# A change to a kernel

A Trainium2 kernel in raw Bass. Each change is traced through the code before it is run; then its result is given, and at the end why.

## The inputs

From the reference program:

~~~python
D_MODEL = 1024
BATCH = 1
SEQ = 256
DEPTH = 2
N_MIXERS = 3
BLOCK = 128
RMS_EPS = 1e-6
SWA_HEADS = 16
SWA_KV_HEADS = 2
SWA_HEAD_DIM = 64
SWA_WINDOW = 128
REL_BUCKETS = 32
REL_MAX_DIST = 128
SB_HEADS = 16
SB_HEAD_DIM = 64
MLA_HEADS = 16
MLA_NOPE_DIM = 64
MLA_ROPE_DIM = 32
MLA_V_DIM = 64
MLA_Q_RANK = 384
MLA_KV_RANK = 256
ROPE_THETA = 10000.0
FFN_DIM = 2816
N_EXPERTS = 8
TOP_K = 2
EXPERT_DIM = 3584
kernel_name = 'hybrid_swa_stickbreak_mla_moe_trunk'
_drawn_inputs = setup_inputs
def setup_inputs(seed: int = 0) -> dict:
    key = jax.random.key(seed)
    ks = jax.random.split(key, 24)
    f32 = jnp.float32
    nA, nB, nC = _n_layers_of(0), _n_layers_of(1), _n_layers_of(2)
    n_dense, n_moe = len(range(0, DEPTH, 2)), len(range(1, DEPTH, 2))
    def w(k, shape, fan_in):
        return jax.random.normal(k, shape, f32) * (fan_in ** -0.5)
    def gain(k, shape):
        return 1.0 + 0.02 * jax.random.normal(k, shape, f32)
    qkv_a = (SWA_HEADS + 2 * SWA_KV_HEADS) * SWA_HEAD_DIM
    mla_down = MLA_Q_RANK + MLA_KV_RANK + MLA_ROPE_DIM
    return {
        'x': jax.random.normal(ks[0], (BATCH, SEQ, D_MODEL), f32),
        'rel_bias': 0.5 * jax.random.normal(ks[1], (REL_BUCKETS, SWA_HEADS), f32),
        'attn_norm': gain(ks[2], (DEPTH, D_MODEL)),
        'ffn_norm': gain(ks[3], (DEPTH, D_MODEL)),
        'final_norm': gain(ks[4], (D_MODEL,)),
        'swa_w_qkv': w(ks[5], (nA, D_MODEL, qkv_a), D_MODEL),
        'swa_b_qkv': 0.02 * jax.random.normal(ks[6], (nA, qkv_a), f32),
        'swa_sinks': 0.5 * jax.random.normal(ks[7], (nA, SWA_HEADS), f32),
        'swa_w_o': w(ks[8], (nA, SWA_HEADS * SWA_HEAD_DIM, D_MODEL), SWA_HEADS * SWA_HEAD_DIM),
        'sb_w_qkv': w(ks[9], (nB, D_MODEL, 3 * SB_HEADS * SB_HEAD_DIM), D_MODEL),
        'sb_w_o': w(ks[10], (nB, SB_HEADS * SB_HEAD_DIM, D_MODEL), SB_HEADS * SB_HEAD_DIM),
        'mla_w_down': w(ks[11], (nC, D_MODEL, mla_down), D_MODEL),
        'mla_q_norm': gain(ks[12], (nC, MLA_Q_RANK)),
        'mla_w_uq': w(ks[13], (nC, MLA_Q_RANK, MLA_HEADS * (MLA_NOPE_DIM + MLA_ROPE_DIM)), MLA_Q_RANK),
        'mla_kv_norm': gain(ks[14], (nC, MLA_KV_RANK)),
        'mla_w_ukv': w(ks[15], (nC, MLA_KV_RANK, MLA_HEADS * (MLA_NOPE_DIM + MLA_V_DIM)), MLA_KV_RANK),
        'mla_w_o': w(ks[16], (nC, MLA_HEADS * MLA_V_DIM, D_MODEL), MLA_HEADS * MLA_V_DIM),
        'ffn_w_gate': w(ks[17], (n_dense, D_MODEL, FFN_DIM), D_MODEL),
        'ffn_w_up': w(ks[18], (n_dense, D_MODEL, FFN_DIM), D_MODEL),
        'ffn_w_down': w(ks[19], (n_dense, FFN_DIM, D_MODEL), FFN_DIM),
        'moe_router': w(ks[20], (n_moe, D_MODEL, N_EXPERTS), D_MODEL),
        'moe_w_gate': w(ks[21], (n_moe, N_EXPERTS, D_MODEL, EXPERT_DIM), D_MODEL),
        'moe_w_up': w(ks[22], (n_moe, N_EXPERTS, D_MODEL, EXPERT_DIM), D_MODEL),
        'moe_w_down': w(ks[23], (n_moe, N_EXPERTS, EXPERT_DIM, D_MODEL), EXPERT_DIM),
    }
def setup_inputs(seed=0):
    import zlib
    import numpy as np
    out = dict(_drawn_inputs(seed))
    spreads = {}
    factors = {'final_norm': 2.872, 'swa_sinks': 5.349}
    for name, (base, spread) in spreads.items():
        noise = np.random.default_rng([zlib.crc32(name.encode()), seed]).standard_normal(out[name].shape)
        drawn = base * np.exp(spread * noise) if base else spread * noise
        out[name] = __import__('jax').numpy.asarray(drawn.astype(out[name].dtype))
    for name, factor in factors.items():
        out[name] = (out[name] * factor).astype(out[name].dtype)
    return out
~~~

## The kernel

This version passes the check below. Parts that the changes do not touch are left out, as marked.

~~~python
from contextlib import ExitStack
import numpy as np
import concourse.bass as bass
from concourse import mybir
F32 = mybir.dt.float32
F32R = mybir.dt.float32r
I32 = mybir.dt.int32
ALU = mybir.AluOpType
ACT = mybir.ActivationFunctionType
AX = mybir.AxisListType
P = 128
SEQ, D = 256, 1024
TB = SEQ // P
DT = D // P
HALF = 512
DH = D // HALF
H, HD = 16, 64
FT = H * HD // P
KV = 2
WINDOW = 128
GROUP = 4
BUCKETS, MAX_DIST = 32, 128
FFN = 2816
FFN_TILES = FFN // P
E, EDIM = 8, 3584
BLOCKS = EDIM // HALF
BT = HALF // P
CAP = P
PASSES = -(-SEQ // CAP)
EPS = 1e-6
SCALE = HD ** -0.5
MASKED = -1e30
SOFT_TOP = 30.0
NORMS = [("attn_norm", 0), ("ffn_norm", 0), ("attn_norm", 1), ("ffn_norm", 1), ("final_norm", None)]
NORM_ORDER = [(tb, dh) for dh in range(DH) for tb in range(TB)]
HALF_T = DT // 2
RAW = 7
SPLIT = 3
FFN_BLOCKS = -(-FFN_TILES // BT)
def block_order(blocks):
    order = []
    for b in range(blocks):
        order += [("gate", b), ("up", b)] + ([("down", b - 1)] if b else [])
    return order + [("down", blocks - 1)]
def unit_ends():
    ends, at = [], {}
    def add(name, *keys):
        at[name] = len(ends)
        ends.extend(keys)
# ... lines 50 to 68 left out
ENDS, AT = unit_ends()
N_MOE = AT["moe"]
MOE_UNITS = len(ENDS) - N_MOE
assert MOE_UNITS % RAW == 0 and MOE_UNITS % SPLIT == 0
COUNTED = np.cumsum([key is None for key in ENDS]).tolist()
MOE_COUNTED = COUNTED[-1] - COUNTED[N_MOE - 1]
def end(name):
    n = AT[name]
    later = [v for v in list(AT.values()) + [len(ENDS)] if v > n]
    return min(later) - 1
C_IDENT, C_TRI, C_BEFORE, C_FLIP, C_IOTA = 0, P, 2 * P, 3 * P, 4 * P
C_DESC = C_IOTA + CAP
C_COLS = C_DESC + E
def constants():
    c = np.zeros((P, C_COLS), np.float32)
    i, j = np.arange(P)[:, None], np.arange(P)[None, :]
    c[:, C_IDENT:C_IDENT + P] = i == j
    c[:, C_TRI:C_TRI + P] = -(i >= j).astype(np.float32)
    c[:, C_BEFORE:C_BEFORE + P] = i < j
    c[:, C_FLIP:C_FLIP + P] = i + j == P - 1
    c[:, C_IOTA:C_IOTA + CAP] = np.arange(CAP)
    c[:, C_DESC:C_DESC + E] = E - np.arange(E)
    return c
def bucket_rows():
    dist = (-np.arange(2 * WINDOW)) % WINDOW
    exact = BUCKETS // 2
    far = np.maximum(dist, 1).astype(np.float32)
    large = exact + (np.log(far / np.float32(exact)) / np.float32(np.log(MAX_DIST / exact))
                     * np.float32(BUCKETS - exact)).astype(np.int32)
    bucket = np.where(dist < exact, dist, np.minimum(large, BUCKETS - 1))
    return (np.arange(BUCKETS)[:, None] == bucket[None, :]).astype(np.float32)
class Uses:
    def __init__(self):
        self.at, self.fills, self.frees, self.next = {}, [0] * 8, [0] * 8, 0
    def use(self, key, bank=None, counted=True):
        if bank is None:
            bank = self.next
            self.next = (bank + 1) % 8
        self.at[key] = (bank, self.fills[bank], self.frees[bank])
        self.fills[bank] += 1
        self.frees[bank] += counted
LAST = H // GROUP - 1
SWA_STEPS = ([("scores", 0), ("scores", 1)]
# ... lines 112 to 115 left out
def plan():
    u = Uses()
    u.use("bias rows")
    def transposed(name):
        for j in range(4):
            u.use((name, j))
    transposed("hT0")
    u.use("biases")
    for j in range(FT // 2):
        u.use(("q", j))
        if j == 3:
            for n in range(4):
                u.use(("toeplitz", n))
    u.use("k")
    u.use("v")
    for step, g in SWA_STEPS:
        if step == "scores":
            for half in range(2):
                u.use(("s1", g, half))
                u.use(("s0", g, half))
        elif step == "transpose":
            for t in range(3):
                u.use(("pT", g, t))
        elif step == "values":
            u.use(("oT0", g), u.at[("oT0", g - 1)][0] if g == H // GROUP - 1 else None)
        else:
            for tb in range(TB):
# ... lines 143 to 190 left out
USES, FILLS, FREES = plan()
IN_LOOP = {"g", "u", "y", "gates", "gather", "scatter", "hidT"}
def looped(key):
    return (key if isinstance(key, str) else key[0]) in IN_LOOP
class Steps:
    def __init__(self, engine, sem):
        self.engine, self.sem, self.n, self.i, self.each = engine, sem, 0, None, 0
    def mark(self, instruction):
        instruction.then_inc(self.sem, 1)
        self.n += 1
    def settle(self):
        self.engine.wait_ge(self.sem, self.n if self.i is None else self.i * self.each + self.n)
    def loop(self, i, each):
        self.i, self.each, self.start = i, each, self.n
    def end(self):
        assert self.n - self.start == self.each, (self.n - self.start, self.each)
def build(nc, a):
    ctx = ExitStack()
    with ctx:
        def sb(name, shape, dt=F32):
            return ctx.enter_context(nc.sbuf_tensor(name, shape, dt))
        def sem(name):
            return ctx.enter_context(nc.semaphore(name))
# ... lines 214 to 222 left out
        work = sb("work", [P, 4608])
# ... lines 224 to 238 left out
        v_swa = sb("v_swa", [P, TB, KV * HD])
# ... lines 240 to 245 left out
        rstd = sb("rstd", [P, TB])
        peak = sb("peak", [P, 3, TB, GROUP])
        shift = sb("shift", [P, 3, TB, GROUP])
        sink_gap = sb("sink_gap", [P, 3, TB, GROUP])
        sink_exp = sb("sink_exp", [P, 3, TB, GROUP])
        row_sum = sb("row_sum", [P, 3, TB, GROUP])
        total = sb("total", [P, 3, TB, GROUP])
        inverse = sb("inverse", [P, 3, TB, GROUP])
        route = sb("route", [P, 12, TB, E])
        picks = sb("picks", [P, 12, TB])
# ... lines 256 to 259 left out
        ccol = sb("ccol", [P, TB, 1])
        n_items = sb("n_items", [P, 1], I32)
        ident = consts[:, C_IDENT:C_IDENT + P]
        tri = consts[:, C_TRI:C_TRI + P]
        before = consts[:, C_BEFORE:C_BEFORE + P]
        flip = consts[:, C_FLIP:C_FLIP + P]
        iota = consts[:, C_IOTA:C_IOTA + CAP]
        desc = consts[:, C_DESC:C_DESC + E]
        bias_mask = kv_area[:, :].rearrange("p (h k) -> p h k", h=H)
        toeplitz = work[:, 0:H * WINDOW].rearrange("p (h k) -> p h k", h=H)
        onehot = qT[0:BUCKETS, 0, 0:2 * WINDOW]
        hankel = kv_area[:, 0:H * WINDOW]
        bias_rows = work[0:H, H * WINDOW:H * WINDOW + 2 * WINDOW]
        w0 = 3 * P * GROUP
        score = [area.rearrange("p (a k) -> p a k", a=GROUP) for area in
                 (work[:, 0:w0], work[:, w0:2 * w0], h[:, :, :].rearrange("p t d -> p (t d)")[:, 0:w0])]
        probT = work[:, 2 * w0:3 * w0].rearrange("p (a c k) -> p a c k", a=GROUP, c=3)
        probs = work[:, 2 * w0:3 * w0]
        kT = kv_area[:, 0:2048].rearrange("p (t s) -> p t s", t=FT)
        v_sb = kv_area[:, 2048:4096].rearrange("p (t s) -> p t s", t=TB)
        soft = [work[:, n * 768:(n + 1) * 768].rearrange("p (a k) -> p a k", a=2) for n in range(2)]
        fail = [work[:, (2 + n) * 768:(3 + n) * 768].rearrange("p (a k) -> p a k", a=2) for n in range(2)]
        stick = [work[:, (4 + n) * 768:(5 + n) * 768].rearrange("p (a k) -> p a k", a=2) for n in range(2)]
        f_silu = work[:, 0:2 * HALF]
        f_prod = work[:, 2 * HALF:4 * HALF]
        routed = qT
        logits_by_expert = work[0:E, 0:SEQ]
        e_silu = [work[0:CAP, n * HALF:(n + 1) * HALF] for n in range(2)]
        e_prod = [work[0:CAP, (2 + n) * HALF:(3 + n) * HALF] for n in range(2)]
        gathered_high = inT_high[:, 0:DT * CAP // SEQ, :].rearrange("p t (c s) -> p (t c) s", s=CAP)
        gathered_low = inT_low[:, 0:DT * CAP // SEQ, :].rearrange("p t (c s) -> p (t c) s", s=CAP)
        w0 = 4 * HALF
        place = work[:, w0:w0 + TB * CAP].rearrange("p (t s) -> p t s", t=TB)
        w0 += TB * CAP
        weighted = work[:, w0:w0 + TB * CAP].rearrange("p (t s) -> p t s", t=TB)
        w0 += TB * CAP
        gates = work[0:CAP, w0:w0 + SEQ]
        y_sb = qT[0:CAP, 0:D // SEQ, :].rearrange("p t s -> p (t s)")
        bank = ctx.enter_context(nc.psum_tensor("bank", [P, 8, HALF], F32))
        bias_dram = nc.dram_tensor("bias_dram", [H, 2 * WINDOW], F32)
# ... lines 300 to 318 left out
        hankel_loaded = sem("hankel_loaded")
        bias_ready = sem("bias_ready")
# ... lines 321 to 345 left out
        stored = sem("stored")
        def begin(pe, key, i=None):
            b, _, n = USES[key]
            if looped(key):
                pe.wait_ge(psum_free[b], i * FREES[b] + n)
            elif n > 0:
                pe.wait_ge(psum_free[b], n)
            return bank[:, b, :]
        def filled(ins, key):
            ins.then_inc(psum_full[USES[key][0]], 1)
        def full(eng, key, i=None):
            b, n, _ = USES[key]
            eng.wait_ge(psum_full[b], i * FILLS[b] + (n + 1) if looped(key) else n + 1)
            return bank[:, b, :]
        def freed(ins, key):
            ins.then_inc(psum_free[USES[key][0]], 1)
        def taken(eng, key, i=None):
            b, _, n = USES[key]
            eng.wait_ge(psum_free[b], i * FREES[b] + (n + 1) if looped(key) else n + 1)
        def used(eng, n, i=None):
            key = ENDS[n]
            if key is not None:
                full(eng, key, i)
            elif n < N_MOE:
                eng.wait_ge(units_used, COUNTED[n])
            else:
                eng.wait_ge(units_used, i * MOE_COUNTED + COUNTED[n])
        def through(n, i):
            return n + 1 if i is None else i * MOE_UNITS + (n + 1)
# ... lines 375 to 378 left out
        def make_high(act, n, i=None):
            r = n % RAW
            value = 16 * (n // RAW + 1)
            act.wait_ge(raw_full[r], value if i is None else i * (16 * MOE_UNITS // RAW) + value)
            if n >= SPLIT:
                used(act, n - SPLIT, i)
            c = narrow.get(n, HALF)
            nc.scalar.copy(high[n % SPLIT][:, :, 0:c], raw[r][:, :, 0:c]).then_inc(high_done, 1)
        def make_low(dve, n, i=None):
            dve.wait_ge(high_done, through(n, i))
            c = narrow.get(n, HALF)
            nc.vector.tensor_tensor(low[n % SPLIT][:, :, 0:c], raw[n % RAW][:, :, 0:c],
                                    high[n % SPLIT][:, :, 0:c].bitcast(F32), ALU.subtract).then_inc(low_done, 1)
        def hidden(b):
            if b < FFN_BLOCKS - 1:
                return hid_high[:, :], hid_low[:, :]
            return [t[:, 0:HALF // SEQ, :].rearrange("p t s -> p (t s)") for t in (inT_high, inT_low)]
        def by_rows(slot):
            return slot[:, :, :].rearrange("p (t c) n -> p t (c n)", c=DH)
        def probabilities(engine, g):
            s = score[g % 3]
            for tb, c0, c1 in ((1, 0, 2 * P), (0, 2 * P, 3 * P)):
                inv = inverse[:, g % 3, tb, :].unsqueeze(2).to_broadcast([P, GROUP, c1 - c0])
                ins = engine.tensor_tensor(s[:, :, c0:c1], s[:, :, c0:c1], inv, ALU.mult)
            ins.then_inc(probs_ready[g], 1)
        block = ctx.enter_context(nc.Block())
        @block.sync
        def _(sp):
# ... lines 407 to 409 left out
            def load(n, dst, src, i=None):
                if i is not None or n >= RAW:
                    sp.wait_ge(low_done, through(n - RAW, i))
                sp.dma_start(dst, src).then_inc(raw_full[n % RAW], 16)
            def columns(n, w, c0, c1, i=None):
                for k in range(2):
                    r0 = k * HALF_T * P
                    load(n + k, raw[(n + k) % RAW][:, :, 0:c1 - c0],
                         w[r0:r0 + HALF_T * P, c0:c1].rearrange("(t p) n -> p t n", p=P), i)
            def quarters(n, w, c0):
                for k in range(2):
                    for dh in range(DH):
                        m, r0, lo = n + DH * k + dh, k * HALF_T * P, c0 + dh * HALF
                        load(m, raw[m % RAW][:, :, :],
                             w[r0:r0 + HALF_T * P, lo:lo + HALF].rearrange("(t p) n -> p t n", p=P))
            def rows(n, w, r0, r1, i=None):
                for k in range((r1 - r0) // (2 * P)):
                    lo = r0 + 2 * k * P
                    load(n + k, by_rows(raw[(n + k) % RAW]), w[lo:lo + 2 * P, :].rearrange("(t p) n -> p t n", p=P), i)
            w = a["swa_w_qkv"][0]
            for n in range(3):
                columns(AT["qkv0"] + 2 * n, w, n * HALF, min((n + 1) * HALF, w.shape[1]))
                if n == 0:
                    sp.dma_start(bias_tiles[:, :], a["swa_b_qkv"][0, 0:(H + KV) * HD].rearrange("(t p) -> t p", p=P)).then_inc(biases_loaded, 16)
                    sp.dma_start(v_bias[:, :], a["swa_b_qkv"][:, (H + KV) * HD:]).then_inc(small_loaded, 16)
                    sp.dma_start(sinks[:, :], a["swa_sinks"].to_broadcast([P, H])).then_inc(small_loaded, 16)
                    sp.dma_start(router[:, :, :], a["moe_router"][0].rearrange("(t p) e -> p t e", p=P)).then_inc(small_loaded, 16)
# ... lines 437 to 444 left out
            def expert_loads(e, i):
                for kind, b in block_order(BLOCKS):
                    lo, hi = b * HALF, (b + 1) * HALF
                    whole = a["moe_w_" + kind][0]
                    if kind == "down":
                        rows(AT[("moe", kind, b)], whole[bass.ds(e, 1), lo:hi, :].rearrange("o f d -> (o f) d"), 0, HALF, i)
                    else:
                        columns(AT[("moe", kind, b)], whole[bass.ds(e, 1), :, lo:hi].rearrange("o d f -> (o d) f"), 0, HALF, i)
# ... lines 453 to 460 left out
            for tb in range(TB):
                for dh in range(DH):
                    sp.wait_ge(h_ready, TB * DH * (len(NORMS) - 1) + tb * DH + dh + 1)
                    cols = slice(dh * HALF, (dh + 1) * HALF)
                    sp.dma_start(a["out"][0, tb * P:(tb + 1) * P, cols], h[:, tb, cols]).then_inc(stored, 16)
            sp.wait_ge(stored, 16 * TB * DH)
        @block.gpsimd
        def _(pool):
            nc.gpsimd.memset(eps[:, :], EPS).then_inc(eps_set, 1)
            nc.gpsimd.memset(ones[:, :], 1.0).then_inc(ones_set, 1)
            nc.gpsimd.memset(minus_ones[:, :], -1.0).then_inc(ones_set, 1)
            for n in range(4):
                taken(pool, ("toeplitz", n))
            nc.gpsimd.affine_select(out=bias_mask[:, :, WINDOW:2 * WINDOW], in_=toeplitz, compare_op=ALU.is_ge,
                                    fill=MASKED, base=0, pattern=[[0, H], [-1, WINDOW]],
                                    channel_multiplier=1).then_inc(bias_ready, 1)
            nc.gpsimd.affine_select(out=bias_mask[:, :, 0:WINDOW], in_=toeplitz, compare_op=ALU.is_gt,
                                    fill=MASKED, base=0, pattern=[[0, H], [1, WINDOW]],
                                    channel_multiplier=-1).then_inc(bias_ready, 1)
            for g in range(1, LAST):
                pool.wait_ge(inverse_ready, g + 1)
                probabilities(nc.gpsimd, g)
        @block.scalar
        def _(act):
            def load_gain(k):
                name, layer = NORMS[k]
                row = a[name].rearrange("(o d) -> o d", o=1) if layer is None else a[name][layer:layer + 1]
                act.wait_ge(h_ready, TB * DH * k)
                act.dma_start(gain_row[:, :], row.to_broadcast([P, D])).then_inc(gain_loaded, 16)
# ... lines 490 to 493 left out
            def added(name):
                return lambda tb, dh: taken(act, (name, dh, tb))
            highs = [0]
            def split_to(n):
                while highs[0] <= n:
                    make_high(act, highs[0])
                    highs[0] += 1
            def norm(k, wait_for_x):
                nc.scalar.preload_act_table(ACT.Sqrt)
                def squares(tb, dh):
                    wait_for_x(tb, dh)
                    cols = slice(dh * HALF, (dh + 1) * HALF)
                    nc.scalar.activation(h[:, tb, cols], x[:, tb, cols], ACT.Square,
                                         accum_out=sumsq[:, tb, dh:dh + 1]).then_inc(sumsq_ready, 1)
                def square_root(tb):
                    act.wait_ge(total_sq_ready, TB * k + tb + 1)
                    nc.scalar.activation(root[:, tb:tb + 1], total_sq[:, tb:tb + 1], ACT.Sqrt, scale=1.0 / D,
                                         bias=eps[:, :]).then_inc(root_ready, 1)
# ... lines 512 to 516 left out
            def input_part_high(name, j):
                b = full(act, (name, j))
                nc.scalar.copy(inT_high[:, 2 * j:2 * j + 2, :].rearrange("p t s -> p (t s)"), b).then_inc(input_high_ready, 1)
            def input_high(name):
                for j in range(4):
                    input_part_high(name, j)
            act.wait_ge(eps_set, 1)
            norm(0, lambda tb, dh: act.wait_ge(x_loaded[tb], 16))
            b = full(act, "bias rows")
            freed(nc.scalar.copy(bias_rows, b[0:H, 0:2 * WINDOW]), "bias rows")
            taken(act, "bias rows")
            act.dma_start(bias_dram.ap(), bias_rows).then_inc(rows_stored, 16)
            split_to(0)
            input_high("hT0")
            split_to(1)
            act.wait_ge(rows_stored, 16)
            act.dma_start(hankel.rearrange("p (h k) -> p h k", h=H),
                          bass.AP(bias_dram, 1, [[1, P], [2 * WINDOW, H], [1, WINDOW]])).then_inc(hankel_loaded, 16)
            load_gain(1)
            split_to(AT["qkv0"] + 2 + SPLIT)
            for n in range(4):
                b = full(act, ("toeplitz", n))
                freed(nc.scalar.copy(work[:, n * HALF:(n + 1) * HALF], b), ("toeplitz", n))
            split_to(end("qkv0") + 2)
            b = full(act, "v")
            freed(nc.scalar.copy(v_swa[:, :, :].rearrange("p t s -> p (t s)"), b[:, 0:TB * KV * HD]), "v")
            split_to(end("qkv0") + SPLIT)
            for g in range(H // GROUP + 3):
                if g < H // GROUP:
                    s, m = score[g % 3], g % 3
                    act.wait_ge(max_ready, g + 1)
                    for n in range(GROUP):
                        for tb, c0, c1 in ((1, 0, 2 * P), (0, 2 * P, 3 * P)):
                            nc.scalar.activation(s[:, n, c0:c1], s[:, n, c0:c1], ACT.Exp,
                                                 bias=shift[:, m, tb, n:n + 1],
                                                 accum_out=row_sum[:, m, tb, n:n + 1])
                    nc.scalar.activation(sink_exp[:, m, :, :], sink_gap[:, m, :, :], ACT.Exp).then_inc(exp_done, 1)
                if g >= 3:
                    input_part_high("oT0", g - 3)
                if 2 <= g < H // GROUP + 2:
                    for t in range(3):
                        b = full(act, ("pT", g - 2, t))
                        freed(nc.scalar.copy(probs[:, t * HALF:(t + 1) * HALF], b), ("pT", g - 2, t))
                if g == H // GROUP + 1:
                    split_to(AT["wo0"] + SPLIT)
            split_to(end("wo0") + SPLIT - 1)
            norm(1, added("wo0"))
            split_to(end("wo0") + SPLIT)
            input_high("hT1")
            load_gain(2)
            def ffn_high(b):
                cols = 2 * HALF if b < FFN_BLOCKS - 1 else HALF
                for c in range(cols // HALF):
                    taken(act, ("fu", b, c))
                if b == FFN_BLOCKS - 1:
                    full(act, ("fu", b, 0))
                elif b >= 1:
                    used(act, end(("ffn", "down", b - 1)))
                nc.scalar.copy(hidden(b)[0], f_prod[:, 0:cols]).then_inc(f_high_ready, 1)
            for kind, b in block_order(FFN_BLOCKS):
                split_to(end(("ffn", kind, b)) + SPLIT - 1)
                if kind == "gate":
                    for c in range(2 if b < FFN_BLOCKS - 1 else 1):
                        p = full(act, ("fg", b, c))
                        freed(nc.scalar.activation(f_silu[:, c * HALF:(c + 1) * HALF], p, ACT.Silu), ("fg", b, c))
                elif kind == "up" and b in (0, FFN_BLOCKS - 1):
                    ffn_high(b)
# ... lines 584 to 595 left out
            def log_one_plus_exp(b):
                act.wait_ge(clamped_ready, b + 1)
                steps.mark(nc.scalar.activation(soft[b % 2], soft[b % 2], ACT.Exp))
                steps.settle()
                nc.scalar.activation(soft[b % 2], soft[b % 2], ACT.Ln, bias=1.0).then_inc(soft_ready, 1)
# ... lines 601 to 628 left out
            def gathered_part(name, q, i=None):
                b = full(act, (name, q), i)
                nc.scalar.copy(gathered_high[:, 4 * q:4 * q + 4, :],
                               b.rearrange("p (t s) -> p t s", t=4)).then_inc(gathered_high_ready, 1)
            def item(i, last):
                def hidden_high(b):
                    p = full(act, ("hidT", b), i)
                    nc.scalar.copy(hid_high[:, 0:HALF], p).then_inc(input_high_ready, 1)
                done = [SPLIT]
                def split_to(n):
                    while done[0] <= (min(n, MOE_UNITS - 1) if last else n):
                        make_high(act, N_MOE + done[0], i)
                        done[0] += 1
# ... lines 642 to 673 left out
        def _(dve):
            V = nc.vector
            steps = Steps(dve, dve_steps)
            lows = [0]
            def split_to(n):
                while lows[0] <= n:
                    make_low(dve, lows[0])
                    lows[0] += 1
            def add_to_x(key, tb, dh, i=None):
                b = full(dve, key, i)
                part = x[:, tb, dh * HALF:(dh + 1) * HALF]
                ins = V.tensor_tensor(part, part, b, ALU.add)
                freed(ins, key)
                return ins
            def norm(k, name=None, units=()):
                def inverse_root(tb, sums):
                    dve.wait_ge(sumsq_ready, sums)
                    V.tensor_tensor(total_sq[:, tb:tb + 1], sumsq[:, tb, 0:1], sumsq[:, tb, 1:2],
                                    ALU.add).then_inc(total_sq_ready, 1)
                    dve.wait_ge(root_ready, TB * k + tb + 1)
                    steps.mark(V.reciprocal(rstd[:, tb:tb + 1], root[:, tb:tb + 1]))
                def scaled(tb):
                    for dh in range(DH):
                        cols = slice(dh * HALF, (dh + 1) * HALF)
                        V.scalar_tensor_tensor(h[:, tb, cols], x[:, tb, cols], rstd[:, tb:tb + 1], gain_row[:, cols],
                                               ALU.mult, ALU.mult).then_inc(h_ready, 1)
# ... lines 700 to 716 left out
            def input_part_low(name, j):
                inputs[0] += 1
                dve.wait_ge(input_high_ready, inputs[0])
                part = slice(2 * j, 2 * j + 2)
                b = bank[:, USES[(name, j)][0], :].rearrange("p (t s) -> p t s", t=2)
                freed(V.tensor_tensor(inT_low[:, part, :], b, inT_high[:, part, :].bitcast(F32), ALU.subtract), (name, j))
            def input_low(name):
                for j in range(4):
                    input_part_low(name, j)
# ... lines 726 to 729 left out
            b = full(dve, "biases")
            freed(V.tensor_copy(biases[:, :], b[:, 0:(H + KV) * HD // P]), "biases")
            dve.wait_ge(small_loaded, 48)
            V.tensor_scalar(minus_sinks[:, :].rearrange("p (g f j) -> p g f j", g=H // GROUP, f=2),
                            sinks[:, :].rearrange("p (g j f) -> p g f j", g=H // GROUP, f=2),
                            -1.0, None, ALU.mult).then_inc(minus_sinks_ready, 1)
            taken(dve, "biases")
            split_to(SPLIT - 1)
            for j in range(FT // 2):
                split_to(AT["qkv0"] + j // 2 * 2 + SPLIT)
                b = full(dve, ("q", j))
                for s in range(2):
                    t = 2 * j + s
                    ins = V.tensor_scalar(qT[:, t, :], b[:, s * SEQ:(s + 1) * SEQ], biases[:, t:t + 1], SCALE,
                                          ALU.add, ALU.mult)
                freed(ins, ("q", j))
            split_to(end("qkv0") + 2)
            b = full(dve, "k")
            freed(V.tensor_scalar(k_swa[:, :], b[:, 0:SEQ], biases[:, FT:FT + 1], None, ALU.add), "k")
            taken(dve, "k")
            for kv in range(KV):
                for half in range(2):
                    ins = V.tensor_copy(kT_swa[half * HD:(half + 1) * HD, kv, :], k_swa[kv * HD:(kv + 1) * HD, :])
            ins.then_inc(k_swa_ready, 1)
            split_to(end("qkv0") + SPLIT)
            V.tensor_scalar(mask_scale[:, :], ident, -MASKED, None, ALU.mult).then_inc(masks_ready, 1)
            V.tensor_copy(mask_tri[:, :], tri).then_inc(masks_ready, 1)
            dve.wait_ge(bias_ready, 2)
            dve.wait_ge(minus_sinks_ready, 1)
            for g in range(H // GROUP + 3):
                if g < H // GROUP:
                    s, m = score[g % 3], g % 3
                    for half in range(2):
                        first = GROUP * g + half
                        for kind, c0, c1 in (("s1", 0, 2 * P), ("s0", 2 * P, 3 * P)):
                            b = full(dve, (kind, g, half))
                            n = c1 - c0
                            freed(V.tensor_tensor(s[:, 2 * half:2 * half + 2, c0:c1],
                                                  b[:, 0:2 * n].rearrange("p (j k) -> p j k", j=2),
                                                  bias_mask[:, first:first + 3:2, 2 * P - n:2 * P], ALU.add),
                                  (kind, g, half))
                    for half in range(2):
                        for kind in ("s1", "s0"):
                            taken(dve, (kind, g, half))
                    V.tensor_reduce(peak[:, m, 1, :], s[:, :, 0:2 * P], axis=AX.X, op=ALU.max)
                    steps.mark(V.tensor_reduce(peak[:, m, 0, :], s[:, :, 2 * P:3 * P], axis=AX.X, op=ALU.max))
                    steps.settle()
                    ms = minus_sinks[:, GROUP * g:GROUP * (g + 1)].unsqueeze(1).to_broadcast([P, TB, GROUP])
                    steps.mark(V.scalar_tensor_tensor(shift[:, m, :, :], peak[:, m, :, :], -1.0, ms, ALU.mult, ALU.min))
                    steps.settle()
                    V.tensor_tensor(sink_gap[:, m, :, :], shift[:, m, :, :], ms, ALU.subtract).then_inc(max_ready, 1)
                if 1 <= g <= H // GROUP:
                    m = (g - 1) % 3
                    dve.wait_ge(exp_done, g)
# ... lines 784 to 796 left out
            def ffn_low(b):
                cols = 2 * HALF if b < FFN_BLOCKS - 1 else HALF
                dve.wait_ge(f_high_ready, b + 1)
                V.tensor_tensor(hidden(b)[1], f_prod[:, 0:cols], hidden(b)[0].bitcast(F32),
                                ALU.subtract).then_inc(f_low_ready, 1)
# ... lines 802 to 824 left out
            def clamp(b):
                lo = 2 * b % 6
                dve.wait_ge(z_ready, b + 1)
                V.tensor_scalar(soft[b % 2], bank[:, lo:lo + 2, 0:3 * P], SOFT_TOP, None, ALU.min).then_inc(clamped_ready, 1)
            def soft_plus(b):
                lo = 2 * b % 6
                dve.wait_ge(soft_ready, b + 1)
                if b >= 2:
                    for half in range(2):
                        full(dve, ("z", b - 2, half))
                V.tensor_tensor(fail[b % 2], bank[:, lo:lo + 2, 0:3 * P], soft[b % 2], ALU.max).then_inc(fail_ready, 1)
# ... lines 836 to 858 left out
            def link(ins):
                steps.mark(ins)
                steps.settle()
            def wide(v):
                return v.unsqueeze(2).to_broadcast([P, TB, E])
            dsc = desc.unsqueeze(1).to_broadcast([P, TB, E])
            R = [route[:, n, :, :] for n in range(12)]
            K = [picks[:, n, :] for n in range(12)]
# ... lines 867 to 872 left out
            def largest(values, top, first, spare):
                link(V.tensor_reduce(top, values, axis=AX.X, op=ALU.max))
                link(V.tensor_tensor(spare[0], values, wide(top), ALU.is_equal))
                link(V.tensor_tensor(spare[0], spare[0], dsc, ALU.mult))
                link(V.tensor_reduce(spare[1], spare[0], axis=AX.X, op=ALU.max))
                link(V.tensor_tensor(first, spare[0], wide(spare[1]), ALU.is_equal))
# ... lines 879 to 887 left out
            def choose(e):
                steps.mark(V.tensor_copy(pcol[:, :, :], posm[:, :, e]))
                steps.settle()
                for tb in range(TB):
                    ins = V.tensor_scalar(place[:, tb, :], iota, pcol[:, tb, :], None, ALU.is_equal)
                ins.then_inc(place_ready, 1)
            def choose_weights(e):
                steps.mark(V.tensor_copy(ccol[:, :, :], comb[:, :, e]))
                steps.settle()
            def gathered_part(name, q, value):
                dve.wait_ge(gathered_high_ready, value)
                part = slice(4 * q, 4 * q + 4)
                b = bank[:, USES[(name, q)][0], :].rearrange("p (t s) -> p t s", t=4)
                V.tensor_tensor(gathered_low[:, part, :], b, gathered_high[:, part, :].bitcast(F32),
                                ALU.subtract).then_inc(gathered_ready[q], 1)
            def item(i, last):
                def hidden_low(b):
                    dve.wait_ge(input_high_ready, i * BLOCKS + (inputs[0] + b + 1))
                    freed(V.tensor_tensor(hid_low[:, 0:HALF], bank[:, USES[("hidT", b)][0], :],
                                          hid_high[:, 0:HALF].bitcast(F32), ALU.subtract), ("hidT", b))
# ... lines 908 to 912 left out
                def split_to(n):
                    while done[0] <= (min(n, MOE_UNITS - 1) if last else n):
                        make_low(dve, N_MOE + done[0], i)
                        done[0] += 1
# ... lines 917 to 971 left out
        def _(pe):
            def mm(out, lhsT, rhs, start, stop, **kw):
                return nc.tensor.matmul(out, lhsT, rhs, start=start, stop=stop, **kw)
            def unit(n, i=None):
                pe.wait_ge(low_done, through(n, i))
                return high[n % SPLIT], low[n % SPLIT]
            def used_up(ins, n):
                if ENDS[n] is None:
                    ins.then_inc(units_used, 1)
            def product(out, left, right, start, stop, **kw):
                mm(out, left[0], right[0], start, False, **kw)
                mm(out, left[0], right[1], False, False, **kw)
                return mm(out, left[1], right[0], False, stop, **kw)
            arriving = []
            def inputs(t, cols):
                while arriving and arriving[0][1] <= t // 2:
                    taken(pe, arriving.pop(0))
                return inT_high[:, t, cols], inT_low[:, t, cols]
# ... lines 990 to 992 left out
            def transposed(src, name, ready=None):
                for tb in range(TB):
                    for j in range(4):
                        if ready is not None and j % 2 == 0:
                            ready(tb * DH + j // 2 + 1)
                        b = begin(pe, (name, j)) if tb == 0 else bank[:, USES[(name, j)][0], :]
                        for s in range(2):
                            t = 2 * j + s
                            ins = nc.tensor.transpose(b[:, s * SEQ + tb * P:s * SEQ + (tb + 1) * P],
                                                      src[:, tb, t * P:(t + 1) * P], ident)
                        if tb == TB - 1:
                            filled(ins, (name, j))
            def keep_clock(key, n):
                b = begin(pe, key)
                for _ in range(n):
                    mm(b, ident, consts[:, 0:HALF], True, True)
            def transposed_h(k):
                keep_clock((f"hT{k}", 3), 3)
                transposed(h, f"hT{k}", lambda n: pe.wait_ge(h_ready, TB * DH * k + n))
                arriving.extend((f"hT{k}", j) for j in range(4))
                if k > 0:
                    keep_clock((None, ("fg", 0, 0), ("q1", 0), "logits by expert")[k], 2 if k < 3 else 1)
            def from_heads(k):
                arriving.extend((f"oT{k}", j) for j in range(4))
            every = slice(0, SEQ)
            def tokens(tb):
                return slice(tb * P, (tb + 1) * P)
            def by_tokens(name, n0, between=(None,) * 4):
                for k in range(2):
                    for dh in range(DH):
                        n = n0 + DH * k + dh
                        w = unit(n)
                        for tb in range(TB):
# ... lines 1026 to 1030 left out
                            if k == 1:
                                filled(ins, key)
                        used_up(ins, n)
                        if between[n - n0] is not None:
                            between[n - n0]()
            def by_features(keys, n0):
                for k in range(2):
                    w = unit(n0 + k)
                    for j, key in enumerate(keys):
                        b = begin(pe, key) if k == 0 else bank[:, USES[key][0], :]
                        for s in range(2):
                            for t in range(HALF_T):
                                cols = slice((2 * j + s) * P, (2 * j + s + 1) * P)
                                ins = product(b[:, s * SEQ:(s + 1) * SEQ], (w[0][:, t, cols], w[1][:, t, cols]),
                                              inputs(HALF_T * k + t, every), k == 0 and s == 0 and t == 0,
                                              k == 1 and t == HALF_T - 1, skip_group_check=True)
                        if k == 1:
                            filled(ins, key)
                    used_up(ins, n0 + k)
            pe.wait_ge(consts_loaded, 16)
            transposed_h(0)
            pe.wait_ge(biases_loaded, 16)
            b = begin(pe, "biases")
            n = (H + KV) * HD // P
            filled(nc.tensor.transpose(b[:, 0:n], bias_tiles[:, :], ident[0:n, 0:n]), "biases")
            for n in range(2):
                by_features([("q", 2 * n), ("q", 2 * n + 1)], AT["qkv0"] + 2 * n)
                if n == 1:
                    pe.wait_ge(hankel_loaded, 16)
                    for m in range(4):
                        filled(mm(begin(pe, ("toeplitz", m)), flip, hankel[:, m * HALF:(m + 1) * HALF], True, True),
                               ("toeplitz", m))
            pe.wait_ge(small_loaded, 48)
            pe.wait_ge(ones_set, 2)
            n0 = AT["qkv0"] + 4
            for k in range(2):
                w = unit(n0 + k)
                b = begin(pe, "k") if k == 0 else bank[:, USES["k"][0], :]
                for t in range(HALF_T):
                    ins = product(b[:, 0:SEQ], (w[0][:, t, 0:P], w[1][:, t, 0:P]), inputs(HALF_T * k + t, every),
                                  k == 0 and t == 0, k == 1 and t == HALF_T - 1)
                if k == 1:
                    filled(ins, "k")
                b = begin(pe, "v") if k == 0 else bank[:, USES["v"][0], :]
                for tb in range(TB):
                    out = b[:, tb * P:(tb + 1) * P]
                    if k == 0:
                        mm(out, ones[0:1, :], v_bias[:, :], tb == 0, False, skip_group_check=True)
                    for t in range(HALF_T):
                        ins = product(out, inputs(HALF_T * k + t, tokens(tb)), (w[0][:, t, P:2 * P], w[1][:, t, P:2 * P]),
                                      False, k == 1 and t == HALF_T - 1, skip_group_check=True)
                if k == 1:
                    filled(ins, "v")
                used_up(ins, n0 + k)
            def swa_scores(g):
                kv = g * GROUP // (H // KV)
                taken(pe, ("q", g))
                for half in range(2):
                    p0 = half * HD
                    for kind, tb, n in (("s1", 1, 2 * P), ("s0", 0, P)):
                        b = begin(pe, (kind, g, half))
                        for j in range(2):
                            ins = mm(b[:, j * n:(j + 1) * n], qT[p0:p0 + HD, 2 * g + j, tb * P:(tb + 1) * P],
                                     kT_swa[p0:p0 + HD, kv, 0:n], True, True)
                        filled(ins, (kind, g, half))
            def swa_transpose(g):
                s = score[g % 3].rearrange("p a k -> p (a k)")
                pe.wait_ge(probs_ready[g], 1)
                for t in range(3):
                    b = begin(pe, ("pT", g, t))
                    for c in range(4):
                        ins = nc.tensor.transpose(b[:, c * P:(c + 1) * P], s[:, (4 * t + c) * P:(4 * t + c + 1) * P], ident)
                    filled(ins, ("pT", g, t))
            def swa_values(g):
                kv = g * GROUP // (H // KV)
                for t in range(3):
                    taken(pe, ("pT", g, t))
                b = begin(pe, ("oT0", g)).rearrange("p (j s) -> p j s", j=2)
                for half in range(2):
                    for tb, parts in ((0, ((2, 0),)), (1, ((0, 0), (1, 1)))):
                        for c, kb in parts:
                            ins = mm(b[half * HD:(half + 1) * HD, :, tb * P:(tb + 1) * P],
                                     v_swa[:, kb, kv * HD:(kv + 1) * HD], probT[:, 2 * half:2 * half + 2, c, :],
                                     c == parts[0][0], c == parts[-1][0])
                filled(ins, ("oT0", g))
            keep_clock(("s1", 0, 0), 2)
            pe.wait_ge(k_swa_ready, 1)
            taken(pe, "v")
            swa = {"scores": swa_scores, "transpose": swa_transpose, "values": swa_values}
            projects = [n for n, (step, _) in enumerate(SWA_STEPS) if step == "project"]
            def swa_steps(first, last):
                for step, g in SWA_STEPS[first:last]:
                    swa[step](g)
            swa_steps(0, projects[0])
            from_heads(0)
# ... lines 1126 to 1128 left out
            def ffn_down(b):
                n0 = AT[("ffn", "down", b)]
                pe.wait_ge(f_low_ready, b + 1)
                for k in range(end(("ffn", "down", b)) - n0 + 1):
                    w = unit(n0 + k)
                    wh, wl = by_rows(w[0]), by_rows(w[1])
# ... lines 1135 to 1159 left out
            def sb_scores(n):
                taken(pe, ("q1", n // 2))
                taken(pe, ("k1", n // 2))
                for half in range(2):
                    p0 = half * HD
                    b = begin(pe, ("z", n, half))
                    mm(b[:, 0:SEQ], kT[p0:p0 + HD, n, 0:P], qT[p0:p0 + HD, n, :], True, False, skip_group_check=True)
                    mm(b[:, SEQ:SEQ + P], kT[p0:p0 + HD, n, P:SEQ], qT[p0:p0 + HD, n, P:SEQ], False, False,
                       skip_group_check=True)
                    for c in (0, SEQ):
                        ins = mm(b[:, c:c + P], mask_scale[:, :], mask_tri[:, :], False, False, skip_group_check=True)
                ins.then_inc(z_ready, 1)
            def sb_sums(n):
                pe.wait_ge(fail_ready, n + 1)
                for half in range(2):
                    b = bank[:, USES[("z", n, half)][0], :]
                    f = fail[n % 2][:, half, :]
                    mm(b[:, 0:SEQ], tri, f[:, 0:SEQ], False, False, skip_group_check=True)
                    mm(b[:, P:SEQ], minus_ones[:, :], f[:, SEQ:SEQ + P], False, False, skip_group_check=True)
                    ins = mm(b[:, SEQ:SEQ + P], tri, f[:, SEQ:SEQ + P], False, True, skip_group_check=True)
                    filled(ins, ("z", n, half))
# ... lines 1181 to 1234 left out
            def gather(name, i=None):
                for q in range(2):
                    b = begin(pe, (name, q), i)
                    for n in range(4):
                        for tb in range(TB):
                            t = 4 * q + n
                            ins = mm(b[:, n * CAP:(n + 1) * CAP], h[:, tb, t * P:(t + 1) * P], place[:, tb, :],
                                     tb == 0, tb == TB - 1)
                    filled(ins, (name, q))
# ... lines 1244 to 1257 left out
            def transposed_hidden(b, i):
                taken(pe, ("u", b), i)
                out = begin(pe, ("hidT", b), i)
                for s in range(BT):
                    ins = nc.tensor.transpose(out[:, s * CAP:(s + 1) * CAP], e_prod[b % 2][:, s * P:(s + 1) * P],
                                              ident[0:CAP, 0:CAP])
                filled(ins, ("hidT", b))
# ... lines 1265 to 1324 left out
INPUTS = ["x", "rel_bias", "attn_norm", "ffn_norm", "final_norm", "swa_w_qkv", "swa_b_qkv", "swa_sinks", "swa_w_o",
          "sb_w_qkv", "sb_w_o", "ffn_w_gate", "ffn_w_up", "ffn_w_down", "moe_router", "moe_w_gate", "moe_w_up",
          "moe_w_down"]
def kernel(**inputs):
    import concourse.bacc as bacc
    from concourse.bass_utils import run_bass_kernel_spmd
    nc = bacc.Bacc("TRN2", target_bir_lowering=False, num_devices=1)
    arrays = {name: np.ascontiguousarray(inputs[name]) for name in INPUTS}
    arrays["consts"] = constants()
    arrays["onehot"] = bucket_rows()
    a = {name: nc.dram_tensor(f"in_{name}", v.shape, F32, kind="ExternalInput").ap() for name, v in arrays.items()}
    a["out"] = nc.dram_tensor("result", (1, SEQ, D), F32, kind="ExternalOutput").ap()
    build(nc, a)
    result = run_bass_kernel_spmd(nc, [{f"in_{name}": v for name, v in arrays.items()}], core_ids=[0])
    return result.results[0]["result"]
~~~

## The check

Each version is built for the chip and then run in the instruction-level simulator with its race detector on. The run must end, and the outputs must be finite and agree with the reference within bounds. A version can fail by a data race, a semaphore race, a deadlock, NaN or inf, wrong values, a read of memory that it has not written, or a refusal by the build. The simulator fills memory that was never written with NaN and refuses most reads of bytes that still belong to an earlier tile.

## Change 1, to the kernel above

~~~diff
--- before.py
+++ after.py
@@ -123,11 +123,10 @@
     u.use("biases")
     for j in range(FT // 2):
         u.use(("q", j))
-        if j == 3:
-            for n in range(4):
-                u.use(("toeplitz", n))
     u.use("k")
     u.use("v")
+    for n in range(4):
+        u.use(("toeplitz", n))
     for step, g in SWA_STEPS:
         if step == "scores":
             for half in range(2):
@@ -469,14 +468,17 @@
             nc.gpsimd.memset(eps[:, :], EPS).then_inc(eps_set, 1)
             nc.gpsimd.memset(ones[:, :], 1.0).then_inc(ones_set, 1)
             nc.gpsimd.memset(minus_ones[:, :], -1.0).then_inc(ones_set, 1)
-            for n in range(4):
-                taken(pool, ("toeplitz", n))
-            nc.gpsimd.affine_select(out=bias_mask[:, :, WINDOW:2 * WINDOW], in_=toeplitz, compare_op=ALU.is_ge,
-                                    fill=MASKED, base=0, pattern=[[0, H], [-1, WINDOW]],
-                                    channel_multiplier=1).then_inc(bias_ready, 1)
-            nc.gpsimd.affine_select(out=bias_mask[:, :, 0:WINDOW], in_=toeplitz, compare_op=ALU.is_gt,
-                                    fill=MASKED, base=0, pattern=[[0, H], [1, WINDOW]],
-                                    channel_multiplier=-1).then_inc(bias_ready, 1)
+            full(pool, ("toeplitz", 3))
+            for n in range(2):
+                for m in range(2):
+                    taken(pool, ("toeplitz", 2 * n + m))
+                heads = slice(n * H // 2, (n + 1) * H // 2)
+                nc.gpsimd.affine_select(out=bias_mask[:, heads, WINDOW:2 * WINDOW], in_=toeplitz[:, heads, :],
+                                        compare_op=ALU.is_ge, fill=MASKED, base=0, pattern=[[0, H // 2], [-1, WINDOW]],
+                                        channel_multiplier=1).then_inc(bias_ready, 1)
+                nc.gpsimd.affine_select(out=bias_mask[:, heads, 0:WINDOW], in_=toeplitz[:, heads, :],
+                                        compare_op=ALU.is_gt, fill=MASKED, base=0, pattern=[[0, H // 2], [1, WINDOW]],
+                                        channel_multiplier=-1).then_inc(bias_ready, 1)
             for g in range(1, LAST):
                 pool.wait_ge(inverse_ready, g + 1)
                 probabilities(nc.gpsimd, g)
@@ -528,18 +530,17 @@
             act.dma_start(bias_dram.ap(), bias_rows).then_inc(rows_stored, 16)
             split_to(0)
             input_high("hT0")
-            split_to(1)
+            split_to(SPLIT - 1)
             act.wait_ge(rows_stored, 16)
             act.dma_start(hankel.rearrange("p (h k) -> p h k", h=H),
                           bass.AP(bias_dram, 1, [[1, P], [2 * WINDOW, H], [1, WINDOW]])).then_inc(hankel_loaded, 16)
             load_gain(1)
-            split_to(AT["qkv0"] + 2 + SPLIT)
+            split_to(end("qkv0") + 2)
+            b = full(act, "v")
+            freed(nc.scalar.copy(v_swa[:, :, :].rearrange("p t s -> p (t s)"), b[:, 0:TB * KV * HD]), "v")
             for n in range(4):
                 b = full(act, ("toeplitz", n))
                 freed(nc.scalar.copy(work[:, n * HALF:(n + 1) * HALF], b), ("toeplitz", n))
-            split_to(end("qkv0") + 2)
-            b = full(act, "v")
-            freed(nc.scalar.copy(v_swa[:, :, :].rearrange("p t s -> p (t s)"), b[:, 0:TB * KV * HD]), "v")
             split_to(end("qkv0") + SPLIT)
             for g in range(H // GROUP + 3):
                 if g < H // GROUP:
@@ -754,11 +755,12 @@
             split_to(end("qkv0") + SPLIT)
             V.tensor_scalar(mask_scale[:, :], ident, -MASKED, None, ALU.mult).then_inc(masks_ready, 1)
             V.tensor_copy(mask_tri[:, :], tri).then_inc(masks_ready, 1)
-            dve.wait_ge(bias_ready, 2)
             dve.wait_ge(minus_sinks_ready, 1)
             for g in range(H // GROUP + 3):
                 if g < H // GROUP:
                     s, m = score[g % 3], g % 3
+                    if g in (0, H // GROUP // 2):
+                        dve.wait_ge(bias_ready, 2 if g == 0 else 4)
                     for half in range(2):
                         first = GROUP * g + half
                         for kind, c0, c1 in (("s1", 0, 2 * P), ("s0", 2 * P, 3 * P)):
@@ -1055,11 +1057,6 @@
             filled(nc.tensor.transpose(b[:, 0:n], bias_tiles[:, :], ident[0:n, 0:n]), "biases")
             for n in range(2):
                 by_features([("q", 2 * n), ("q", 2 * n + 1)], AT["qkv0"] + 2 * n)
-                if n == 1:
-                    pe.wait_ge(hankel_loaded, 16)
-                    for m in range(4):
-                        filled(mm(begin(pe, ("toeplitz", m)), flip, hankel[:, m * HALF:(m + 1) * HALF], True, True),
-                               ("toeplitz", m))
             pe.wait_ge(small_loaded, 48)
             pe.wait_ge(ones_set, 2)
             n0 = AT["qkv0"] + 4
@@ -1082,6 +1079,9 @@
                 if k == 1:
                     filled(ins, "v")
                 used_up(ins, n0 + k)
+            pe.wait_ge(hankel_loaded, 16)
+            for m in range(4):
+                filled(mm(begin(pe, ("toeplitz", m)), flip, hankel[:, m * HALF:(m + 1) * HALF], True, True), ("toeplitz", m))
             def swa_scores(g):
                 kv = g * GROUP // (H // KV)
                 taken(pe, ("q", g))
@@ -1113,7 +1113,6 @@
                                      v_swa[:, kb, kv * HD:(kv + 1) * HD], probT[:, 2 * half:2 * half + 2, c, :],
                                      c == parts[0][0], c == parts[-1][0])
                 filled(ins, ("oT0", g))
-            keep_clock(("s1", 0, 0), 2)
             pe.wait_ge(k_swa_ready, 1)
             taken(pe, "v")
             swa = {"scores": swa_scores, "transpose": swa_transpose, "values": swa_values}
~~~

### Trace

1. The diff, in order.
   - `plan`: the four `toeplitz` uses move from after `("q", 3)` to after `"v"`, so banks rotate differently.
   - Pool: `full` on toeplitz 3, then two half-head passes of two `affine_select`s each. `bias_ready` now reaches 4. Buffers are `bias_mask` (kv_area) and `toeplitz` (work).
   - ACT: the first `split_to(1)` becomes `split_to(SPLIT - 1)`. The split to `end("qkv0") + 2` and the v copy now precede the toeplitz copies.
   - DVE: `bias_ready` is waited for at 2 when g = 0 and at 4 when g = 2.
   - PE: the `hankel_loaded` wait and the flip matmuls move after v, and `keep_clock(("s1", 0, 0), 2)` goes.

2. Banks. From the printed part of `plan`: bias rows 0, hT0 1..4, biases 5, q0 6, q1 7, q2 0, q3 1. Before the change: toeplitz 2..5, k 6, v 7. After it: k 2, v 3, toeplitz 4, 5, 6, 7. Both orders end with next = 0, and every bank gains one fill and one free. So scores g = 0 use banks 0, 1, 2, 3 and g = 1 use 4, 5, 6, 7 if step 0 and step 1 of `SWA_STEPS` follow directly, as the first printed line says. Later uses keep their numbers.

3. Does a moved bank wait go wrong? k in bank 2 waits `psum_free[2] >= 1` (hT0 part 1, freed by DVE). v in bank 3 waits for hT0 part 2. Toeplitz 0 in bank 4 waits for hT0 part 3, toeplitz 1 for biases, 2 for q0, 3 for q1. All these frees come on DVE before its k step. The second free of each bank can occur only after PE has seen the first, so increments by DVE and then ACT cannot change places. This closes.

4. Can the new order hang? ACT: highs 0..2 need only loads, since `used` starts at n = 3. It issues the hankel DMA, then `load_gain(1)` waits `h_ready >= 4`, which the first norm supplies. By the printed indexing qkv0 has units 0..5, so `split_to(end("qkv0") + 2)` makes highs up to 7, and high 7 needs use of unit 4. PE at unit 4 needs low 4, which needs high 4 and use of unit 1. DVE has split to 5 before q2 and to 7 before k. PE finishes v with unit 5, ACT copies v, PE passes `hankel_loaded` and fills toeplitz, ACT copies them, then high 8 needs unit 5. DVE's low 8 follows. No cycle appears. The exact entries of `unit_ends` are left out, but the printed keys agree.

5. Who protects the hankel bytes? `hankel` is `kv_area[:, 0:2048]`. Pool's first half writes `bias_mask` heads 0..7, which at 256 columns per head is exactly kv_area 0..2047. Toeplitz 0 and 1 being copied would not prove that matmuls 2 and 3 have read hankel 1024..2047. The line `full(pool, ("toeplitz", 3))` waits `psum_full[7] >= 2` (q1, then toeplitz 3), and the Trainium skill's TensorE page states that matmuls start and complete in program order. All four reads are over. This closes on that line.

6. Are Pool's inputs written? For n = 0, `heads` is 0..7, work 0..1023. `taken` on toeplitz 0 and 1 waits `psum_free[4] >= 2` and `psum_free[5] >= 2`, raised by ACT's copies into work 0..511 and 512..1023. For n = 1, heads 8..15 are work 1024..2047, covered by toeplitz 2 and 3 with `psum_free[6] >= 2` and `psum_free[7] >= 2`. The two outputs of a pass are disjoint columns of `bias_mask`. The slice starts `0 * H // 2 = 0` and `1 * H // 2 = 8`, and the patterns hold 8 x 128 elements. All operands are SBUF, legal for this engine. The mask does not depend on the head, so zero step with 8 heads is right.

7. Does DVE read mask heads that are ready? At g = 0, `first:first + 3:2` names heads 0, 2 and 1, 3; at g = 1, heads 4..7. Both lie in the first half and `bias_ready >= 2` covers them. At g = 2 the heads are 8..11 and the wait is 4; at g = 3, heads 12..15. The reads close.

8. What does DVE write at g = 0? `score[0]` is `work[:, 0:w0]` with w0 = 3 * 128 * 4 = 1536, each `a` taking 384 columns. Half 0 writes a = 0, 1, work 0..767. Half 1 writes a = 2, 3, work 768..1535. `toeplitz` is work 0..2047. Is anyone still using work 1024..1535 when `bias_ready` is 2? Pool's second pass, n = 1, reads `toeplitz[:, 8:16, :]`, work 1024..2047, in both its `affine_select`s, and raises `bias_ready` to 3 and 4 only afterwards. Formerly both whole-width selects were finished at `bias_ready >= 2`, so the same wait released the entire area. Now it releases only 0..1023.

9. Is there another edge that orders the two? DVE's `full(dve, (kind, 0, 1))` waits for PE scores g = 0. PE before that waits for `("q", 0)` taken, `k_swa_ready`, v taken (the ACT copy issued before the toeplitz copies), `hankel_loaded`, and frees of banks 0..3: q2, q3, k, v. None comes from Pool's second pass. `minus_sinks_ready` and the lows up to unit 8 do not either: high 8 on ACT follows the toeplitz copies in issue order, and DVE's `split_to(end("qkv0") + SPLIT)` waits for it. ACT being strict FIFO then places ACT's toeplitz 2 and 3 writes ahead, so the writer side is plausibly covered. It says nothing about Pool's reads. The suspicion stands: DVE writes columns 1024..1535 while Pool may be reading them.

10. g = 1 writes `score[1]`, work 1536..3071, overlapping Pool's read of 1536..2047. PE scores g = 1 need banks 4..7 freed, which shows ACT finished its copies, but Pool is again absent. The wait for 4 comes only at g = 2, after both writes. This is a second instance of the same missing order.

11. Removed `keep_clock`: it only wrote bank 0 without `filled`, and `swa_scores` performs its own `begin`. The v wait stays. This closes.

12. Weighing. Hang, bank and hankel concerns close on printed lines. The fault met first is DVE's g = 0, half 1 write of work 1024..1535 against Pool's second-pass reads, with no ordering on any schedule. A detector that looks for missing order should report it before output values are compared; on timing, overwritten inputs could also spoil heads 8..11. The forecast is a data race.

Verdict before the run: it fails with a data race (chance of passing: 4 in 100).

### Result

The version failed with a data race.

~~~text
RaceCondition: Single-core race (core 0)
WRITE(work) without proper synchronization with prior op READ(work) which is Pool instruction #12, but this WRITE is only synchronized with Pool instructions through #10.
Prior Instruction I-787 :  PL TensorScalarAffineSelect out=[dt.float32@kv_area_set+2048:[[4096, 128], [256, 8], [1, 128]]] in=[R[Pool_val_-246811958_788], dt.float32@work_set+1024:[[4608, 128], [1, 1024]]] base=0 pattern=[[0, 8], [1, 128]] channel_multiplier=-1 compare_op=AluOpType.is_gt fill_value=nan  update:S[bias_ready]++1
Current Instruction I-1921 : DVE TensorTensor wait:S[psum_full2]>=3 out=[dt.float32@work_set+768:[[4608, 128], [384, 2], [1, 256]]] in=[dt.float32@bank_set+1024:[[4096, 128], [1, 512]], dt.float32@kv_area_set+256:[[4096, 128], [512, 2], [1, 256]]] op=AluOpType.add  update:S[psum_free2]++1
~~~

## Trying a fix

Step 8 found this race; step 10 found its g = 1 form. Pool #12 reads `work` from 1024; DVE's `work_set+768` write is half 1, ordered only through #10. Half 0 stays below 768, so only half 1 and later writes need `bias_ready` at 4.

~~~diff
--- before.py
+++ after.py
@@ -760,7 +760,7 @@
                 if g < H // GROUP:
                     s, m = score[g % 3], g % 3
-                    if g in (0, H // GROUP // 2):
-                        dve.wait_ge(bias_ready, 2 if g == 0 else 4)
                     for half in range(2):
+                        if g == 0:
+                            dve.wait_ge(bias_ready, 2 * half + 2)
                         first = GROUP * g + half
                         for kind, c0, c1 in (("s1", 0, 2 * P), ("s0", 2 * P, 3 * P)):
~~~

Half 0 of g = 0 still follows only the first pass and writes columns 0..767. The wait for 4 now stands before half 1, and DVE order carries it to g = 1 and to the mask reads at g = 2 and 3. Pool's second pass needs nothing that DVE does after half 0, so no cycle arises. The remaining risk is a second fault elsewhere in the reordered banks that the first one hid. Chance of passing: 90 in 100.

The patched version passed the check.

The run confirms the cure: both writes the trace doubted, half 1 of g = 0 and g = 1, now follow Pool's second pass. It shows no second fault; the patched version was not run on a chip. Only half 0 of g = 0 may still overlap that pass; the scores from half 1 on may not. Placing `toeplitz` in `work` columns clear of `score[0]`, with `bias_rows` and `probs` minded, would mend g = 0: `work` has only 1536 columns outside `score[0]` and `score[1]`, and `toeplitz` needs 2048, so it would still overlap `score[1]`, and g = 1 would have to follow whichever pass reads the shared columns.

## Why change 1 failed

A semaphore value releases only the reads finished before its increment; code and message both show it. In the passing kernel `bias_ready` at 2 came after two whole-width selects, so it released all of `toeplitz` for DVE's writes as well as making all mask heads ready. With half-width selects, 2 vouches for the first pass alone.

A chip is exposed too: the Trainium skill's architecture page calls unsynchronised concurrent access between engines a real hazard, and an overwritten input can give wrong mask entries among heads 8..15. How often this would happen on a chip was not measured.

The trace in hindsight. The forecast was right, by the real cause. Step 8 decided it, with step 9 excluding another edge.

One step is false, harmlessly. Step 2: "every bank gains one fill and one free"; the six moved uses (four toeplitz, k, v) touch banks 2..7 only, and banks 0 and 1 gain none.

Step 4 rested partly on the left-out `unit_ends`; the run of the patched version went to its end, which bears out the finding that nothing hangs. Step 10's second instance, `score[1]` on work 1536..2047, is not named by the message; in the patched version the wait before half 1 of g = 0 precedes that write too.

To carry over. When one operation is split into parts and a consumer's wait is lowered to the first part, check the consumer's writes as well as its reads: any buffer that overlaps the later parts' inputs loses the protection the whole-operation count gave.
